# A change to a kernel

A Trainium2 kernel in Tile. Each change is traced through the code before it is run; then its result is given, and at the end why.

## The reference

~~~python
import math
import jax, jax.numpy as jnp
from jax import lax
import numpy as np
D_MODEL = 1024
BATCH = 1
SEQ = 512
DEPTH = 2
N_MIXERS = 2
N_RET = (DEPTH + 1) // 2
N_LRU = DEPTH // 2
RET_HEADS = D_MODEL // 256
RET_DK = 256
RET_DV = 2 * RET_DK
RET_QK_W = RET_HEADS * RET_DK
RET_V_W = RET_HEADS * RET_DV
RET_CHUNK = 128
ROPE_BASE = 10000.0
LRU_WIDTH = 1536
LRU_BLOCK = 256
LRU_BLOCKS = LRU_WIDTH // LRU_BLOCK
LRU_CONV = 4
LRU_C = 8.0
D_FF = ((8 * D_MODEL // 3 + 255) // 256) * 256
NORM_EPS = 1e-6
kernel_name = "hybrid_retention_rglru_sandwich"
def rms_norm(x, g):
    xf = x.astype(jnp.float32)
    y = xf * lax.rsqrt(jnp.mean(xf * xf, axis=-1, keepdims=True) + NORM_EPS)
    return (y * g.astype(jnp.float32)).astype(x.dtype)
def rope(x, pos):
    half = x.shape[-1] // 2
    inv = 1.0 / (ROPE_BASE ** (jnp.arange(half, dtype=jnp.float32) / half))
    ang = pos.astype(jnp.float32)[:, None] * inv[None, :]
    cos = jnp.cos(ang)[None, :, None, :]
    sin = jnp.sin(ang)[None, :, None, :]
    x1, x2 = x[..., :half], x[..., half:]
    return jnp.concatenate([x1 * cos - x2 * sin, x1 * sin + x2 * cos], axis=-1)
def retention_mixer(x, w_in, w_out):
    B, S, _ = x.shape
    H, DK, DV, C = RET_HEADS, RET_DK, RET_DV, RET_CHUNK
    N = S // C
    proj = x @ w_in
    q, k, v, g = jnp.split(proj, [RET_QK_W, 2 * RET_QK_W, 2 * RET_QK_W + RET_V_W], axis=-1)
    pos = jnp.arange(S)
    q = rope(q.reshape(B, S, H, DK).astype(jnp.float32), pos)
    k = rope(k.reshape(B, S, H, DK).astype(jnp.float32), pos) * (DK ** -0.5)
    v = v.reshape(B, S, H, DV).astype(jnp.float32)
    log_gamma = jnp.log1p(-jnp.exp2(-5.0 - jnp.arange(H, dtype=jnp.float32)))
    idx = jnp.arange(C, dtype=jnp.float32)
    rel = idx[:, None] - idx[None, :]
    causal = rel >= 0
    decay = jnp.where(causal[None],
                      jnp.exp(jnp.where(causal, rel, 0.0)[None] * log_gamma[:, None, None]),
                      0.0)
    q_decay = jnp.exp((idx[:, None] + 1.0) * log_gamma[None, :])
    k_decay = jnp.exp((C - 1.0 - idx[:, None]) * log_gamma[None, :])
    chunk_decay = jnp.exp(C * log_gamma)
    qc = q.reshape(B, N, C, H, DK)
    kc = k.reshape(B, N, C, H, DK)
    vc = v.reshape(B, N, C, H, DV)
    scores = jnp.einsum('bnqhd,bnkhd->bnhqk', qc, kc) * decay[None, None]
    intra = jnp.einsum('bnhqk,bnkhe->bnqhe', scores, vc)
    def step(state, inp):
        qi, ki, vi = inp
        out = jnp.einsum('bchd,bhde->bche', qi, state) * q_decay[None, :, :, None]
        state = state * chunk_decay[None, :, None, None] + jnp.einsum(
            'bchd,bche->bhde', ki * k_decay[None, :, :, None], vi)
        return state, out
    state0 = jnp.zeros((B, H, DK, DV), jnp.float32)
    _, inter = lax.scan(step, state0, (qc.transpose(1, 0, 2, 3, 4),
                                       kc.transpose(1, 0, 2, 3, 4),
                                       vc.transpose(1, 0, 2, 3, 4)))
    o = (intra + inter.transpose(1, 0, 2, 3, 4)).reshape(B, S, H, DV)
    mu = jnp.mean(o, axis=-1, keepdims=True)
    oc = o - mu
    o = oc * lax.rsqrt(jnp.mean(oc * oc, axis=-1, keepdims=True) + NORM_EPS)
    o = o.reshape(B, S, RET_V_W).astype(x.dtype) * jax.nn.silu(g)
    return o @ w_out
def rglru_mixer(x, w_in, conv_w, conv_b, gate_w, gate_b, a_param, w_out):
    B, S, _ = x.shape
    proj = x @ w_in
    y_branch, u = jnp.split(proj, 2, axis=-1)
    y_branch = jax.nn.gelu(y_branch, approximate=True)
    u = lax.conv_general_dilated(
        u, conv_w[:, None, :], window_strides=(1,), padding=[(LRU_CONV - 1, 0)],
        dimension_numbers=('NWC', 'WIO', 'NWC'), feature_group_count=LRU_WIDTH) + conv_b
    ub = u.reshape(B, S, LRU_BLOCKS, LRU_BLOCK)
    gates = jnp.einsum('bsnk,gnkj->gbsnj', ub, gate_w) + gate_b[:, None, None]
    gates = jax.nn.sigmoid(gates.astype(jnp.float32)).reshape(2, B, S, LRU_WIDTH)
    r, i = gates[0], gates[1]
    log_a = -LRU_C * r * jax.nn.softplus(-a_param.astype(jnp.float32))
    a = jnp.exp(log_a)
    mult = jnp.sqrt(-jnp.expm1(2.0 * log_a))
    b = mult * (i * u.astype(jnp.float32))
    def combine(lhs, rhs):
        a1, b1 = lhs
        a2, b2 = rhs
        return a1 * a2, a2 * b1 + b2
    _, h = lax.associative_scan(combine, (a, b), axis=1)
    return (h.astype(x.dtype) * y_branch) @ w_out
def swiglu_ffn(x, w_in, w_out):
    gate, up = jnp.split(x @ w_in, 2, axis=-1)
    return (jax.nn.silu(gate) * up) @ w_out
def setup_inputs(seed: int = 0) -> dict:
    key = jax.random.key(seed)
    ks = jax.random.split(key, 16)
    f32 = jnp.float32
    def normal(k, shape, fan_in):
        return jax.random.normal(k, shape, f32) * (fan_in ** -0.5)
    x = jax.random.normal(ks[0], (BATCH, SEQ, D_MODEL), f32)
    ret_w_in = normal(ks[1], (N_RET, D_MODEL, 2 * RET_QK_W + 2 * RET_V_W), D_MODEL)
    ret_w_out = normal(ks[2], (N_RET, RET_V_W, D_MODEL), RET_V_W)
    lru_w_in = normal(ks[3], (N_LRU, D_MODEL, 2 * LRU_WIDTH), D_MODEL)
    lru_conv_w = normal(ks[4], (N_LRU, LRU_CONV, LRU_WIDTH), LRU_CONV)
    lru_conv_b = 0.01 * jax.random.normal(ks[5], (N_LRU, LRU_WIDTH), f32)
    lru_gate_w = normal(ks[6], (N_LRU, 2, LRU_BLOCKS, LRU_BLOCK, LRU_BLOCK), LRU_BLOCK)
    lru_gate_b = 0.01 * jax.random.normal(ks[7], (N_LRU, 2, LRU_BLOCKS, LRU_BLOCK), f32)
    a0 = jax.random.uniform(ks[8], (N_LRU, LRU_WIDTH), f32, minval=0.9, maxval=0.999)
    lru_a_param = jnp.log(a0) - jnp.log1p(-a0)
    lru_w_out = normal(ks[9], (N_LRU, LRU_WIDTH, D_MODEL), LRU_WIDTH)
    norm_g = 1.0 + 0.02 * jax.random.normal(ks[10], (DEPTH, 4, D_MODEL), f32)
    ffn_w_in = normal(ks[11], (DEPTH, D_MODEL, 2 * D_FF), D_MODEL)
    ffn_w_out = normal(ks[12], (DEPTH, D_FF, D_MODEL), D_FF)
    return {"x": x, "ret_w_in": ret_w_in, "ret_w_out": ret_w_out,
            "lru_w_in": lru_w_in, "lru_conv_w": lru_conv_w, "lru_conv_b": lru_conv_b,
            "lru_gate_w": lru_gate_w, "lru_gate_b": lru_gate_b, "lru_a_param": lru_a_param,
            "lru_w_out": lru_w_out, "norm_g": norm_g,
            "ffn_w_in": ffn_w_in, "ffn_w_out": ffn_w_out}
def reference(x, ret_w_in, ret_w_out, lru_w_in, lru_conv_w, lru_conv_b, lru_gate_w,
              lru_gate_b, lru_a_param, lru_w_out, norm_g, ffn_w_in, ffn_w_out):
    for layer in range(DEPTH):
        j = layer // N_MIXERS
        h = rms_norm(x, norm_g[layer, 0])
        if layer % N_MIXERS == 0:
            m = retention_mixer(h, ret_w_in[j], ret_w_out[j])
        else:
            m = rglru_mixer(h, lru_w_in[j], lru_conv_w[j], lru_conv_b[j], lru_gate_w[j],
                            lru_gate_b[j], lru_a_param[j], lru_w_out[j])
        x = x + rms_norm(m, norm_g[layer, 1])
        f = swiglu_ffn(rms_norm(x, norm_g[layer, 2]), ffn_w_in[layer], ffn_w_out[layer])
        x = x + rms_norm(f, norm_g[layer, 3])
    return x
_drawn_inputs = setup_inputs
def setup_inputs(seed=0):
    import zlib
    import numpy as np
    out = dict(_drawn_inputs(seed))
    spreads = {}
    factors = {'lru_gate_b': 22.854}
    for name, (base, spread) in spreads.items():
        noise = np.random.default_rng([zlib.crc32(name.encode()), seed]).standard_normal(out[name].shape)
        drawn = base * np.exp(spread * noise) if base else spread * noise
        out[name] = __import__('jax').numpy.asarray(drawn.astype(out[name].dtype))
    for name, factor in factors.items():
        out[name] = (out[name] * factor).astype(out[name].dtype)
    return out
~~~

## The kernel

This version passes the check below.

~~~python
from contextlib import ExitStack
import numpy as np
import concourse.bass as bass
import concourse.tile as tile
from concourse import mybir
from concourse._compat import with_exitstack
F32 = mybir.dt.float32
F32R = mybir.dt.float32r
I32 = mybir.dt.int32
AF = mybir.ActivationFunctionType
ALU = mybir.AluOpType
P = 128
S = 512
D = 1024
KD = D // P
HEADS = 4
RW = 1536
NB = 6
DFF = 2816
KF = DFF // P
EPS = 1e-6
GAMMA_L0 = -5.0
BIG = 66
WRAW = 3
WBUF = 6
FIRST = 3
FULL = ((0, S),)
HALVES = ((0, S // 2), (S // 2, S))
@with_exitstack
def trunk(ctx: ExitStack, tc: tile.TileContext, t: dict):
    nc = tc.nc
    act, dve, pool, pe = nc.scalar, nc.vector, nc.gpsimd, nc.tensor
    cp = ctx.enter_context(tc.tile_pool(name="cp", bufs=1))
    bp = ctx.enter_context(tc.tile_pool(name="bp", bufs=BIG))
    wp = ctx.enter_context(tc.tile_pool(name="wp", bufs=WBUF))
    sp = ctx.enter_context(tc.tile_pool(name="sp", bufs=2))
    pp = ctx.enter_context(tc.tile_pool(name="pp", bufs=6, space=bass.MemoryType.PSUM))
    def big(name, dt=F32):
        return bp.tile([P, S], dt, tag="big", name=name)
    def acc(name):
        return pp.tile([P, S], F32, tag="acc", name=name)
    def aux(name):
        return pp.tile([P, S], F32, tag="aux", name=name, bufs=2)
    def chunk(src, cols, name):
        raw = wp.tile([P, 1024], F32, tag="raw", name=f"wr_{name}", bufs=WRAW)
        hi = wp.tile([P, 1024], F32R, tag="whi", name=f"wh_{name}")
        lo = wp.tile([P, 1024], F32R, tag="wlo", name=f"wl_{name}")
        nc.sync.dma_start(raw[:, :cols], src)
        act.copy(hi[:, :cols], raw[:, :cols])
        dve.tensor_tensor(lo[:, :cols], raw[:, :cols], hi[:, :cols].bitcast(F32), op=ALU.subtract)
        return hi, lo
    def mm3(out, l, r, first, last):
        (lh, ll), (rh, rl) = l, r
        pe.matmul(out, lhsT=lh, rhs=rh, start=first, stop=False)
        pe.matmul(out, lhsT=lh, rhs=rl, start=False, stop=False)
        pe.matmul(out, lhsT=ll, rhs=rh, start=False, stop=last)
    def weights(name, w, K):
        return [chunk(w[:, c:min(c + 4, K)].rearrange("p k m -> p (k m)"), 256 * (min(c + 4, K) - c), f"{name}_{c}")
                for c in range(0, K, 4)]
    def products(ps, cks, K, X, a, b):
        for c in range(0, K, 4):
            hi, lo = cks[c // 4]
            for m in range(2):
                for k in range(c, min(c + 4, K)):
                    o = (k - c) * 256 + m * P
                    mm3(ps[m][:, a:b], (hi[:, o:o + P], lo[:, o:o + P]),
                        (X[k][0][:, a:b], X[k][1][:, a:b]), k == 0, k == K - 1)
    def groups(names, ws, K, X, spans=FULL):
        cks = [weights(n, w, K) for n, w in zip(names, ws)]
        pss = [[acc(f"ps_{n}_{m}") for m in range(2)] for n in names]
        for a, b in spans:
            for ps, ck in zip(pss, cks):
                products(ps, ck, K, X, a, b)
        return pss
    ident = cp.tile([P, P], F32, name="ident")
    nc.sync.dma_start(ident, t["ident"])
    ones_sq = cp.tile([P, P], F32, name="ones_sq")
    pool.memset(ones_sq, 1.0)
    ng = cp.tile([P, 8, KD], F32, name="ng")
    nc.sync.dma_start(ng, t["norm_g"])
    def rchain(ssq, a, b, n, name, out):
        nt = (b - a) // P
        ps = aux(f"st_{name}_{a}")
        for i in range(nt):
            pe.matmul(ps[:, i:i + 1], lhsT=ssq[:, a + i * P:a + (i + 1) * P], rhs=ones_sq[:, 0:1], start=True, stop=True)
        m = sp.tile([P, 4], F32, tag="m", name=f"m_{name}_{a}")[:, :nt]
        y = sp.tile([P, 4], F32, tag="y", name=f"y_{name}_{a}", bufs=4)[:, :nt]
        ti = sp.tile([P, 4], I32, tag="ti", name=f"ti_{name}_{a}")[:, :nt]
        tm = sp.tile([P, 4], F32, tag="tm", name=f"tm_{name}_{a}")[:, :nt]
        dve.tensor_scalar(out=m, in0=ps[:, :nt], scalar1=1.0 / n, scalar2=EPS, op0=ALU.mult, op1=ALU.add)
        dve.tensor_scalar(out=ti, in0=m.bitcast(I32), scalar1=1, scalar2=None, op0=ALU.logical_shift_right)
        dve.tensor_scalar(out=y.bitcast(I32), in0=ti, scalar1=-1, scalar2=0x5F3759DF, op0=ALU.mult, op1=ALU.add)
        dve.tensor_scalar(out=m, in0=m, scalar1=-0.5, scalar2=None, op0=ALU.mult)
        for _ in range(3):
            dve.tensor_tensor(tm, y, y, op=ALU.mult)
            dve.tensor_tensor(tm, tm, m, op=ALU.mult)
            dve.scalar_tensor_tensor(out=y, in0=tm, scalar=1.5, in1=y, op0=ALU.add, op1=ALU.mult)
        pr = aux(f"rb_{name}_{a}")
        for i in range(nt):
            dg = sp.tile([P, P], F32, tag="dg", name=f"dg_{name}_{a}_{i}", bufs=4)
            dve.tensor_scalar(out=dg, in0=ident, scalar1=y[:, i:i + 1], scalar2=None, op0=ALU.mult)
            pe.matmul(pr[:, i * P:(i + 1) * P], lhsT=ones_sq, rhs=dg, start=True, stop=True)
        if out is not None:
            act.copy(out[:, a:b], pr[:, :b - a])
        return pr, y
    def split(src, name, a=0, b=S, into=None):
        hi, lo = into or (big(f"{name}_hi", F32R), big(f"{name}_lo", F32R))
        act.copy(hi[:, a:b], src[:, a:b])
        dve.tensor_tensor(lo[:, a:b], src[:, a:b], hi[:, a:b].bitcast(F32), op=ALU.subtract)
        return hi, lo
    class Pre:
        def __init__(self, gi, name):
            self.gi, self.name = gi, name
            self.X = [None] * KD
            self.ssq = None
            self.rb = big(f"rb_{name}")
            self.cols = {}
        def add(self, j, x, a, b):
            if self.X[j] is None:
                self.X[j] = (big(f"X{self.name}_{j}h", F32R), big(f"X{self.name}_{j}l", F32R))
            hi, lo = self.X[j]
            g = ng[:, self.gi, j:j + 1]
            act.activation(hi[:, a:b], x[:, a:b], AF.Copy, scale=g)
            dve.scalar_tensor_tensor(out=lo[:, a:b], in0=x[:, a:b], scalar=g, in1=hi[:, a:b].bitcast(F32), op0=ALU.mult, op1=ALU.subtract)
            if j == 0:
                if self.ssq is None:
                    self.ssq = big(f"pssq_{self.name}")
                act.square(self.ssq[:, a:b], x[:, a:b])
            else:
                sq = big(f"psq_{self.name}_{j}_{a}")
                act.square(sq[:, a:b], x[:, a:b])
                pool.tensor_tensor(self.ssq[:, a:b], self.ssq[:, a:b], sq[:, a:b], op=ALU.add)
            if j == KD - 1:
                _, y = rchain(self.ssq, a, b, D, f"pre{self.name}", self.rb)
                for i in range((b - a) // P):
                    self.cols[a // P + i] = y[:, i:i + 1]
    def out_proj(name, w, K, H, gi, x_src, pre, out=None):
        yg = [big(f"y{name}_{j}") for j in range(KD)]
        xs = [None] * KD
        for j in range(KD):
            xs[j] = x_src(j)
        st = big(f"ssq_{name}")
        def tile_done(j, ps, a, b):
            if j == 0:
                act.square(st[:, a:b], ps[:, a:b])
            else:
                sq = big(f"sq_{name}_{j}_{a}")
                act.square(sq[:, a:b], ps[:, a:b])
                dve.tensor_tensor(st[:, a:b], st[:, a:b], sq[:, a:b], op=ALU.add)
            act.activation(yg[j][:, a:b], ps[:, a:b], AF.Copy, scale=ng[:, gi, j:j + 1])
        for g in range(KD // 2):
            last = g == KD // 2 - 1
            cks = weights(f"{name}{g}", w[g], K)
            for a, b in HALVES if last else FULL:
                ps = [acc(f"ps_{name}{g}_{m}_{a}") for m in range(2)]
                products(ps, cks, K, H, a, b)
                for m in range(2):
                    tile_done(2 * g + m, ps[m], a, b)
                if not last:
                    continue
                pr, _ = rchain(st, a, b, D, f"post{name}", None)
                for j in range(KD):
                    dve.tensor_tensor(yg[j][:, a:b], yg[j][:, a:b], pr[:, :b - a], op=ALU.mult)
                    dve.tensor_tensor(yg[j][:, a:b], yg[j][:, a:b], xs[j][:, a:b], op=ALU.add)
                    if pre is not None:
                        pre.add(j, yg[j], a, b)
                    else:
                        nc.sync.dma_start(out[j * P:(j + 1) * P, a:b], yg[j][:, a:b])
        return yg
    pre0 = Pre(0, "r")
    def load_x(j):
        x = big(f"x_{j}")
        nc.sync.dma_start(x, t["x"][j * P:(j + 1) * P])
        return x
    for j in range(KD):
        pre0.add(j, load_x(j), 0, S)
    X = pre0.X
    rb = pre0.rb
    cosr, sinr = big("cosr"), big("sinr")
    for tb, src in ((cosr, "cos"), (sinr, "sin")):
        raw = big(f"{src}_raw")
        nc.sync.dma_start(raw, t[src])
        dve.tensor_tensor(tb, raw, rb, op=ALU.mult)
    def rope(ps, name):
        a, b, c = big(f"{name}_a"), big(f"{name}_b"), big(f"{name}_c")
        dve.tensor_tensor(a, ps[0], cosr, op=ALU.mult)
        dve.tensor_tensor(b, ps[1], sinr, op=ALU.mult)
        dve.tensor_tensor(a, a, b, op=ALU.subtract)
        dve.tensor_tensor(b, ps[0], sinr, op=ALU.mult)
        dve.tensor_tensor(c, ps[1], cosr, op=ALU.mult)
        dve.tensor_tensor(b, b, c, op=ALU.add)
        return split(a, f"{name}1"), split(b, f"{name}2")
    Hf = []
    for h in range(HEADS):
        dec = sp.tile([P, 640], F32, tag="dec", name=f"dec_{h}", bufs=1)
        nc.sync.dma_start(dec, t["decay"][h])
        for ps in groups([f"q{h}"], [t["w_q"][h]], KD, X):
            q = rope(ps, f"q{h}")
        for ps in groups([f"k{h}"], [t["w_k"][h]], KD, X):
            k = rope(ps, f"k{h}")
        pv = [acc(f"pv{h}_{i}") for i in range(4)]
        for c in range(4):
            hi, lo = chunk(t["w_v"][h][:, 2 * c:2 * c + 2].rearrange("p k m -> p (k m)"), 1024, f"v{h}_{c}")
            for i in range(4):
                for kk in range(2):
                    kt = 2 * c + kk
                    mm3(pv[i], (X[kt][0][:, i * P:(i + 1) * P], X[kt][1][:, i * P:(i + 1) * P]),
                        (hi[:, kk * 512:(kk + 1) * 512], lo[:, kk * 512:(kk + 1) * 512]), kt == 0, kt == KD - 1)
        V = []
        for i in range(4):
            vs = big(f"vs{h}_{i}")
            sm = sp.tile([P, 1], F32, tag="sm", name=f"sm{h}_{i}", bufs=4)
            act.activation(vs, pv[i], AF.Copy, scale=pre0.cols[i], accum_out=sm)
            nm = sp.tile([P, 1], F32, tag="nm", name=f"nm{h}_{i}", bufs=4)
            dve.tensor_scalar(out=nm, in0=sm, scalar1=-1.0 / 512, scalar2=None, op0=ALU.mult)
            vh, vl = big(f"v{h}_{i}h", F32R), big(f"v{h}_{i}l", F32R)
            act.activation(vh, vs, AF.Identity, bias=nm)
            dve.scalar_tensor_tensor(out=vl, in0=vs, scalar=nm, in1=vh.bitcast(F32), op0=ALU.add, op1=ALU.subtract)
            V.append((vh, vl))
        Sc = []
        sh = [big(f"s{h}_{i}h", F32R) for i in range(3)]
        sl = [big(f"s{h}_{i}l", F32R) for i in range(3)]
        for i in range(4):
            q0 = min(i * P, 256)
            n = S - q0
            ps = acc(f"psc{h}_{i}")
            for d in range(2):
                mm3(ps[:, :n], (k[d][0][:, i * P:(i + 1) * P], k[d][1][:, i * P:(i + 1) * P]),
                    (q[d][0][:, q0:], q[d][1][:, q0:]), d == 0, d == 1)
            sf = big(f"sf{h}_{i}")
            d0 = P + q0 - i * P
            dve.tensor_tensor(sf[:, :n], ps[:, :n], dec[:, d0:d0 + n], op=ALU.mult)
            o = 256 if i == 3 else 0
            hi, lo = sh[min(i, 2)][:, o:o + n], sl[min(i, 2)][:, o:o + n]
            act.copy(hi, sf[:, :n])
            dve.tensor_tensor(lo, sf[:, :n], hi.bitcast(F32), op=ALU.subtract)
            Sc.append((hi, lo, q0, n))
        sg = []
        for g in range(2):
            for ps in groups([f"g{h}_{g}"], [t["w_g"][2 * h + g]], KD, X):
                for m in range(2):
                    gr = big(f"sg{h}_{2 * g + m}")
                    dve.tensor_tensor(gr, ps[m], rb, op=ALU.mult)
                    act.activation(gr, gr, AF.Silu)
                    sg.append(gr)
        ssq = None
        for e in range(4):
            ps = acc(f"pav{h}_{e}")
            for i in range(4):
                hi, lo, q0, n = Sc[i]
                mm3(ps[:, q0:], (V[i][0][:, e * P:(e + 1) * P], V[i][1][:, e * P:(e + 1) * P]), (hi, lo), i == 0, i == 3)
            sq = big(f"osq{h}_{e}")
            act.square(sq, ps)
            if ssq is None:
                ssq = sq
            else:
                pool.tensor_tensor(ssq, ssq, sq, op=ALU.add)
            dve.tensor_tensor(sg[e], ps, sg[e], op=ALU.mult)
        pr, _ = rchain(ssq, 0, S, 512, f"gn{h}", None)
        for e in range(4):
            dve.tensor_tensor(sg[e], sg[e], pr, op=ALU.mult)
            Hf.append(sg[e])
    H = [split(x, f"Hr{i}") for i, x in enumerate(Hf)]
    pre = Pre(2, "f0")
    x1 = out_proj("ro", t["w_ro"], 16, H, 1, load_x, pre)
    def ffn(layer, pre, x, nxt, out=None):
        X, rb = pre.X, pre.rb
        H = []
        for g0, n in [(0, FIRST)] + [(g, 1) for g in range(FIRST, KF)]:
            gs = range(g0, g0 + n)
            pss = groups([f"fi{layer}_{g}" for g in gs], [t["w_fi"][layer * KF + g] for g in gs], KD, X, HALVES if n > 1 else FULL)
            for g, ps in zip(gs, pss):
                gr, ur = big(f"gr{layer}_{g}"), big(f"ur{layer}_{g}")
                dve.tensor_tensor(gr, ps[0], rb, op=ALU.mult)
                dve.tensor_tensor(ur, ps[1], rb, op=ALU.mult)
                act.activation(gr, gr, AF.Silu)
                dve.tensor_tensor(gr, gr, ur, op=ALU.mult)
                H.append(split(gr, f"Hf{layer}_{g}"))
        return out_proj(f"fo{layer}_", t["w_fo"][4 * layer:4 * layer + 4], KF, H, 4 * layer + 3, lambda j: x[j], nxt, out)
    pre2 = Pre(4, "l")
    x2 = ffn(0, pre, x1, pre2)
    X, rb = pre2.X, pre2.rb
    NT = RW // P
    lv = cp.tile([P, 8, NT], F32, name="lv")
    nc.sync.dma_start(lv, t["lru_v"])
    ab = cp.tile([P, NT], F32, name="ab")
    e = cp.tile([P, NT], F32, name="e")
    s = cp.tile([P, NT], F32, name="s")
    s2 = cp.tile([P, NT], F32, name="s2")
    ap_ = lv[:, 7]
    act.activation(ab, ap_, AF.Abs)
    act.activation(e, ab, AF.Exp, scale=-1.0)
    dve.tensor_scalar(out=s, in0=e, scalar1=2.0, scalar2=None, op0=ALU.add)
    dve.reciprocal(s, s)
    dve.tensor_tensor(s, s, e, op=ALU.mult)
    dve.tensor_tensor(s2, s, s, op=ALU.mult)
    dve.tensor_scalar(out=e, in0=s2, scalar1=2.0 / 17, scalar2=2.0 / 15, op0=ALU.mult, op1=ALU.add)
    for n in (13, 11, 9, 7, 5, 3, 1):
        dve.tensor_tensor(e, e, s2, op=ALU.mult)
        dve.tensor_scalar(out=e, in0=e, scalar1=2.0 / n, scalar2=None, op0=ALU.add)
    dve.tensor_tensor(e, e, s, op=ALU.mult)
    dve.tensor_scalar(out=ab, in0=ap_, scalar1=-1.0, scalar2=0.0, op0=ALU.mult, op1=ALU.max)
    dve.tensor_tensor(e, e, ab, op=ALU.add)
    n8 = cp.tile([P, NT], F32, name="n8")
    p4 = cp.tile([P, NT], F32, name="p4")
    dve.tensor_scalar(out=n8, in0=e, scalar1=-8.0, scalar2=None, op0=ALU.mult)
    dve.tensor_scalar(out=p4, in0=e, scalar1=4.0, scalar2=None, op0=ALU.mult)
    H, GY, U, HS = [None] * NT, {}, {}, {}
    def y_branch(blk, ps):
        for m in range(2):
            ct = 2 * blk + m
            y = big(f"yb{ct}")
            dve.tensor_tensor(y, ps[m], rb, op=ALU.mult)
            act.activation(y, y, AF.Gelu_apprx_tanh)
            GY[ct] = y
    def u_branch(blk, ps):
        for m in range(2):
            ct = 2 * blk + m
            up = sp.tile([P, S + 3], F32, tag="up", name=f"up{ct}")
            pool.memset(up[:, 0:3], 0.0)
            dve.tensor_tensor(up[:, 3:], ps[m], rb, op=ALU.mult)
            u = big(f"u{ct}")
            act.activation(u, up[:, 3:], AF.Identity, bias=lv[:, 4, ct:ct + 1], scale=lv[:, 3, ct:ct + 1])
            for w in range(3):
                dve.scalar_tensor_tensor(out=u, in0=up[:, w:w + S], scalar=lv[:, w, ct:ct + 1], in1=u, op0=ALU.mult, op1=ALU.add)
            U[ct] = (u, split(u, f"us{ct}"))
    def recurrence(blk):
        hi, lo = chunk(t["w_lg"][blk], 1024, f"lg{blk}")
        gates = {}
        for gt in range(2):
            for m in range(2):
                ct = 2 * blk + m
                ps = acc(f"pg{blk}_{gt}_{m}")
                for kk in range(2):
                    o = (kk * 2 + gt) * 256 + m * P
                    mm3(ps, (hi[:, o:o + P], lo[:, o:o + P]), U[2 * blk + kk][1], kk == 0, kk == 1)
                gg = big(f"gate{blk}_{gt}_{m}")
                act.activation(gg, ps, AF.Sigmoid, bias=lv[:, 5 + gt, ct:ct + 1])
                gates[gt, m] = gg
        ws = []
        for m in range(2):
            ct = 2 * blk + m
            w = big(f"w{ct}")
            act.activation(w, gates[0, m], AF.Tanh, scale=p4[:, ct:ct + 1])
            ws.append(w)
        for m in range(2):
            ct = 2 * blk + m
            act.activation(gates[0, m], gates[0, m], AF.Exp, scale=n8[:, ct:ct + 1])
        for m in range(2):
            act.activation(ws[m], ws[m], AF.Sqrt)
        for m in range(2):
            ct = 2 * blk + m
            a, i, w, u = gates[0, m], gates[1, m], ws[m], U[ct][0]
            dve.tensor_tensor(i, i, u, op=ALU.mult)
            dve.scalar_tensor_tensor(out=w, in0=a, scalar=1.0, in1=w, op0=ALU.add, op1=ALU.mult)
            dve.tensor_tensor(i, i, w, op=ALU.mult)
            dve.tensor_tensor_scan(u, a, i, 0.0, op0=ALU.mult, op1=ALU.add)
            HS[ct] = u
    def merge(blk):
        for ct in (2 * blk, 2 * blk + 1):
            dve.tensor_tensor(GY[ct], GY[ct], HS[ct], op=ALU.mult)
            H[ct] = split(GY[ct], f"Hl{ct}")
    for blk, ps in enumerate(groups([f"y{g}" for g in range(FIRST)], [t["w_li"][g] for g in range(FIRST)], KD, X, HALVES)):
        y_branch(blk, ps)
    for blk in range(NB):
        for ps in groups([f"u{blk}"], [t["w_li"][NB + blk]], KD, X):
            u_branch(blk, ps)
        if blk:
            recurrence(blk - 1)
            merge(blk - 1)
        if FIRST <= blk + 2 < NB:
            for ps in groups([f"y{blk + 2}"], [t["w_li"][blk + 2]], KD, X):
                y_branch(blk + 2, ps)
    recurrence(NB - 1)
    merge(NB - 1)
    pre3 = Pre(6, "f1")
    x3 = out_proj("lo", t["w_lo"], NT, H, 5, lambda j: x2[j], pre3)
    ffn(1, pre3, x3, None, t["out"])
def _tiles(w, groups):
    K, M = w.shape
    return np.ascontiguousarray(w.reshape(K // P, P, groups, M // groups).transpose(2, 1, 0, 3))
def _cols(v):
    v = np.asarray(v)
    return np.ascontiguousarray(np.moveaxis(v.reshape(*v.shape[:-1], -1, P), -1, 0))
def kernel(x, ret_w_in, ret_w_out, lru_w_in, lru_conv_w, lru_conv_b, lru_gate_w, lru_gate_b, lru_a_param, lru_w_out, norm_g, ffn_w_in, ffn_w_out):
    import concourse.bacc as bacc
    from concourse.bass_utils import run_bass_kernel_spmd
    f = np.float32
    inv = f(1.0) / (f(10000.0) ** (np.arange(P, dtype=f) / f(P)))
    ang = np.arange(S, dtype=f)[None, :] * inv[:, None]
    lg = np.log1p(-np.exp2(f(GAMMA_L0) - np.arange(HEADS, dtype=f))).astype(np.float64)
    rel = np.arange(640)[None, :] - P - np.arange(P)[:, None]
    decay = np.where(rel >= 0, np.exp(np.maximum(rel, 0)[None] * lg[:, None, None]) / 16.0, 0.0).astype(f)
    wi = np.asarray(ret_w_in)[0]
    fi = np.asarray(ffn_w_in).reshape(2, KD, P, 2, KF, P).transpose(0, 4, 2, 1, 3, 5)
    fo = np.asarray(ffn_w_out)
    lgw = np.asarray(lru_gate_w)[0].reshape(2, NB, 2, P, 256).transpose(1, 3, 2, 0, 4)
    arrays = {
        "x": np.asarray(x)[0].T,
        "w_q": _tiles(wi[:, :1024], 4),
        "w_k": _tiles(wi[:, 1024:2048], 4),
        "w_v": _tiles(wi[:, 2048:4096], 4),
        "w_g": _tiles(wi[:, 4096:], 8),
        "w_ro": _tiles(np.asarray(ret_w_out)[0], 4),
        "w_fi": fi.reshape(2 * KF, P, KD, 256),
        "w_fo": np.concatenate([_tiles(fo[0], 4), _tiles(fo[1], 4)]),
        "w_li": _tiles(np.asarray(lru_w_in)[0], 12),
        "w_lg": lgw.reshape(NB, P, 1024),
        "w_lo": _tiles(np.asarray(lru_w_out)[0], 4),
        "norm_g": _cols(np.asarray(norm_g).reshape(8, D)),
        "lru_v": np.concatenate([_cols(np.asarray(lru_conv_w)[0]), _cols(lru_conv_b), _cols(np.asarray(lru_gate_b)[0].reshape(2, RW)), _cols(lru_a_param)], axis=1),
        "cos": np.cos(ang),
        "sin": np.sin(ang),
        "decay": decay,
        "ident": np.eye(P, dtype=f),
    }
    nc = bacc.Bacc("TRN2", target_bir_lowering=False, num_devices=1)
    ins, t = {}, {}
    for name, a in arrays.items():
        a = np.ascontiguousarray(a)
        ins[f"in_{name}"] = a
        t[name] = nc.dram_tensor(f"in_{name}", a.shape, F32, kind="ExternalInput").ap()
    t["out"] = nc.dram_tensor("out_x", (D, S), F32, kind="ExternalOutput").ap()
    with tile.TileContext(nc) as tc:
        trunk(tc, t)
    r = run_bass_kernel_spmd(nc, [ins], core_ids=[0])
    return np.ascontiguousarray(r.results[0]["out_x"].T)[None]
~~~

## The check

Each version is built for the chip and then run in the instruction-level simulator with its race detector on. The run must end, and the outputs must be finite and agree with the reference within bounds. A version can fail by a data race, a semaphore race, a deadlock, NaN or inf, wrong values, a read of memory that it has not written, or a refusal by the build. The simulator fills memory that was never written with NaN and refuses most reads of bytes that still belong to an earlier tile. Tile gives a tile its slot at its first write; tiles of one tag take their slots in the order in which the code first writes them, while other ready work may be reordered; a deadlock over slots is found when the kernel is built.

## Change 1, to the kernel above

~~~diff
--- before.py
+++ after.py
@@ -1,3 +1,4 @@
+import heapq
 from contextlib import ExitStack
 import numpy as np
 import concourse.bass as bass
@@ -19,10 +20,16 @@
 DFF = 2816
 KF = DFF // P
 EPS = 1e-6
+W_R = 2200
+W_S = 2500
+W_P = 13000
+PRIO = 400
 GAMMA_L0 = -5.0
+LRU_ORDER = [(x[:-1], int(x[-1])) for x in "y0 y1 y2 u0 u1 lg0 u2 lg1 u3 lg2 u4 lg3 y3 u5 lg4 y4 y5 lg5".split()]
 BIG = 66
 WRAW = 3
 WBUF = 6
+AHEAD = 3
 FIRST = 3
 FULL = ((0, S),)
 HALVES = ((0, S // 2), (S // 2, S))
@@ -41,68 +48,116 @@
         return pp.tile([P, S], F32, tag="acc", name=name)
     def aux(name):
         return pp.tile([P, S], F32, tag="aux", name=name, bufs=2)
-    def chunk(src, cols, name):
-        raw = wp.tile([P, 1024], F32, tag="raw", name=f"wr_{name}", bufs=WRAW)
-        hi = wp.tile([P, 1024], F32R, tag="whi", name=f"wh_{name}")
-        lo = wp.tile([P, 1024], F32R, tag="wlo", name=f"wl_{name}")
-        nc.sync.dma_start(raw[:, :cols], src)
-        act.copy(hi[:, :cols], raw[:, :cols])
-        dve.tensor_tensor(lo[:, :cols], raw[:, :cols], hi[:, :cols].bitcast(F32), op=ALU.subtract)
-        return hi, lo
+    order, where, ready = [], {}, {}
+    def plan(name, w, K):
+        for c in range(0, K, 4):
+            n = min(4, K - c)
+            where[name, c] = len(order)
+            order.append((w[:, c:c + n].rearrange("p k m -> p (k m)"), 256 * n, f"{name}_{c}"))
+    def plan_flat(name, parts):
+        for c, src in enumerate(parts):
+            where[name, c] = len(order)
+            order.append((src, 1024, f"{name}_{c}"))
+    def chunk(name, c):
+        i = where[name, c]
+        for j in range(len(ready), min(i + 1 + AHEAD, len(order))):
+            src, cols, nm = order[j]
+            raw = wp.tile([P, 1024], F32, tag="raw", name=f"wr_{nm}", bufs=WRAW)
+            hi = wp.tile([P, 1024], F32R, tag="whi", name=f"wh_{nm}")
+            lo = wp.tile([P, 1024], F32R, tag="wlo", name=f"wl_{nm}")
+            nc.sync.dma_start(raw[:, :cols], src)
+            act.copy(hi[:, :cols], raw[:, :cols])
+            dve.tensor_tensor(lo[:, :cols], raw[:, :cols], hi[:, :cols].bitcast(F32), op=ALU.subtract)
+            ready[j] = hi, lo
+        return ready[i]
+    class Later:
+        def __init__(self):
+            self.now, self.queue, self.n = 0, [], 0
+        def after(self, ns, fn):
+            heapq.heappush(self.queue, (self.now + ns, self.n, fn))
+            self.n += 1
+        def pop(self):
+            due, _, fn = heapq.heappop(self.queue)
+            self.now = max(self.now, due)
+            fn()
+        def step(self, ns):
+            end = self.now + ns
+            while self.queue and self.queue[0][0] <= end:
+                self.pop()
+            self.now = end
+        def until(self, cond):
+            while not cond():
+                self.pop()
+    later = Later()
     def mm3(out, l, r, first, last):
         (lh, ll), (rh, rl) = l, r
         pe.matmul(out, lhsT=lh, rhs=rh, start=first, stop=False)
         pe.matmul(out, lhsT=lh, rhs=rl, start=False, stop=False)
         pe.matmul(out, lhsT=ll, rhs=rh, start=False, stop=last)
-    def weights(name, w, K):
-        return [chunk(w[:, c:min(c + 4, K)].rearrange("p k m -> p (k m)"), 256 * (min(c + 4, K) - c), f"{name}_{c}")
-                for c in range(0, K, 4)]
-    def products(ps, cks, K, X, a, b):
+        later.step(3 * out.shape[-1] * 0.42)
+    def products(ps, name, K, X, a, b):
         for c in range(0, K, 4):
-            hi, lo = cks[c // 4]
+            hi, lo = chunk(name, c)
             for m in range(2):
                 for k in range(c, min(c + 4, K)):
+                    later.until(lambda: X[k] is not None)
                     o = (k - c) * 256 + m * P
                     mm3(ps[m][:, a:b], (hi[:, o:o + P], lo[:, o:o + P]),
                         (X[k][0][:, a:b], X[k][1][:, a:b]), k == 0, k == K - 1)
-    def groups(names, ws, K, X, spans=FULL):
-        cks = [weights(n, w, K) for n, w in zip(names, ws)]
+    def group(name, X):
+        ps = [acc(f"ps_{name}_{m}") for m in range(2)]
+        products(ps, name, KD, X, 0, S)
+        return ps
+    def first_groups(names, pre, done):
         pss = [[acc(f"ps_{n}_{m}") for m in range(2)] for n in names]
-        for a, b in spans:
-            for ps, ck in zip(pss, cks):
-                products(ps, ck, K, X, a, b)
-        return pss
+        for i, (a, b) in enumerate(HALVES):
+            later.until(lambda: pre.there > i)
+            for k, (ps, n) in enumerate(zip(pss, names)):
+                products(ps, n, KD, pre.X, a, b)
+                if i == 1 and k < len(names) - 1:
+                    pass
+        later.until(lambda: pre.scaled > 1)
+        for k, ps in enumerate(pss):
+            done(k, ps)
     ident = cp.tile([P, P], F32, name="ident")
-    nc.sync.dma_start(ident, t["ident"])
+    nc.gpsimd.dma_start(ident, t["ident"])
     ones_sq = cp.tile([P, P], F32, name="ones_sq")
     pool.memset(ones_sq, 1.0)
     ng = cp.tile([P, 8, KD], F32, name="ng")
-    nc.sync.dma_start(ng, t["norm_g"])
-    def rchain(ssq, a, b, n, name, out):
+    nc.scalar.dma_start(ng, t["norm_g"])
+    def rchain(ssq, a, b, n, name, then, wait):
         nt = (b - a) // P
-        ps = aux(f"st_{name}_{a}")
-        for i in range(nt):
-            pe.matmul(ps[:, i:i + 1], lhsT=ssq[:, a + i * P:a + (i + 1) * P], rhs=ones_sq[:, 0:1], start=True, stop=True)
-        m = sp.tile([P, 4], F32, tag="m", name=f"m_{name}_{a}")[:, :nt]
-        y = sp.tile([P, 4], F32, tag="y", name=f"y_{name}_{a}", bufs=4)[:, :nt]
-        ti = sp.tile([P, 4], I32, tag="ti", name=f"ti_{name}_{a}")[:, :nt]
-        tm = sp.tile([P, 4], F32, tag="tm", name=f"tm_{name}_{a}")[:, :nt]
-        dve.tensor_scalar(out=m, in0=ps[:, :nt], scalar1=1.0 / n, scalar2=EPS, op0=ALU.mult, op1=ALU.add)
-        dve.tensor_scalar(out=ti, in0=m.bitcast(I32), scalar1=1, scalar2=None, op0=ALU.logical_shift_right)
-        dve.tensor_scalar(out=y.bitcast(I32), in0=ti, scalar1=-1, scalar2=0x5F3759DF, op0=ALU.mult, op1=ALU.add)
-        dve.tensor_scalar(out=m, in0=m, scalar1=-0.5, scalar2=None, op0=ALU.mult)
-        for _ in range(3):
-            dve.tensor_tensor(tm, y, y, op=ALU.mult)
-            dve.tensor_tensor(tm, tm, m, op=ALU.mult)
-            dve.scalar_tensor_tensor(out=y, in0=tm, scalar=1.5, in1=y, op0=ALU.add, op1=ALU.mult)
-        pr = aux(f"rb_{name}_{a}")
-        for i in range(nt):
-            dg = sp.tile([P, P], F32, tag="dg", name=f"dg_{name}_{a}_{i}", bufs=4)
-            dve.tensor_scalar(out=dg, in0=ident, scalar1=y[:, i:i + 1], scalar2=None, op0=ALU.mult)
-            pe.matmul(pr[:, i * P:(i + 1) * P], lhsT=ones_sq, rhs=dg, start=True, stop=True)
-        if out is not None:
-            act.copy(out[:, a:b], pr[:, :b - a])
-        return pr, y
+        def sums():
+            ps = aux(f"st_{name}_{a}")
+            for i in range(nt):
+                pe.matmul(ps[:, i:i + 1], lhsT=ssq[:, a + i * P:a + (i + 1) * P], rhs=ones_sq[:, 0:1], start=True, stop=True)
+            m = sp.tile([P, 4], F32, tag="m", name=f"m_{name}_{a}")[:, :nt]
+            y = sp.tile([P, 4], F32, tag="y", name=f"y_{name}_{a}", bufs=4)[:, :nt]
+            ti = sp.tile([P, 4], I32, tag="ti", name=f"ti_{name}_{a}")[:, :nt]
+            tm = sp.tile([P, 4], F32, tag="tm", name=f"tm_{name}_{a}")[:, :nt]
+            with tc.high_priority(offset=PRIO):
+                dve.tensor_scalar(out=m, in0=ps[:, :nt], scalar1=1.0 / n, scalar2=EPS, op0=ALU.mult, op1=ALU.add)
+                dve.tensor_scalar(out=ti, in0=m.bitcast(I32), scalar1=1, scalar2=None, op0=ALU.logical_shift_right)
+                dve.tensor_scalar(out=y.bitcast(I32), in0=ti, scalar1=-1, scalar2=0x5F3759DF, op0=ALU.mult, op1=ALU.add)
+                dve.tensor_scalar(out=m, in0=m, scalar1=-0.5, scalar2=None, op0=ALU.mult)
+                cs = [(y[:, i:i + 1], m[:, i:i + 1], tm[:, i:i + 1]) for i in range(nt)]
+                for _ in range(3):
+                    for y1, m1, t1 in cs:
+                        dve.tensor_scalar(out=t1, in0=y1, scalar1=y1, scalar2=m1, op0=ALU.mult, op1=ALU.mult)
+                    for y1, m1, t1 in cs:
+                        dve.scalar_tensor_tensor(out=y1, in0=t1, scalar=1.5, in1=y1, op0=ALU.add, op1=ALU.mult)
+                dgs = []
+                for i in range(nt):
+                    dg = sp.tile([P, P], F32, tag="dg", name=f"dg_{name}_{a}_{i}", bufs=4)
+                    dve.tensor_scalar(out=dg, in0=ident, scalar1=y[:, i:i + 1], scalar2=None, op0=ALU.mult)
+                    dgs.append(dg)
+            def spread():
+                pr = aux(f"rb_{name}_{a}")
+                for i in range(nt):
+                    pe.matmul(pr[:, i * P:(i + 1) * P], lhsT=ones_sq, rhs=dgs[i], start=True, stop=True)
+                then(pr, y)
+            later.after(W_R, spread)
+        later.after(wait, sums)
     def split(src, name, a=0, b=S, into=None):
         hi, lo = into or (big(f"{name}_hi", F32R), big(f"{name}_lo", F32R))
         act.copy(hi[:, a:b], src[:, a:b])
@@ -115,6 +170,7 @@
             self.ssq = None
             self.rb = big(f"rb_{name}")
             self.cols = {}
+            self.there = self.scaled = 0
         def add(self, j, x, a, b):
             if self.X[j] is None:
                 self.X[j] = (big(f"X{self.name}_{j}h", F32R), big(f"X{self.name}_{j}l", F32R))
@@ -131,34 +187,30 @@
                 act.square(sq[:, a:b], x[:, a:b])
                 pool.tensor_tensor(self.ssq[:, a:b], self.ssq[:, a:b], sq[:, a:b], op=ALU.add)
             if j == KD - 1:
-                _, y = rchain(self.ssq, a, b, D, f"pre{self.name}", self.rb)
-                for i in range((b - a) // P):
-                    self.cols[a // P + i] = y[:, i:i + 1]
-    def out_proj(name, w, K, H, gi, x_src, pre, out=None):
+                def then(pr, y):
+                    act.copy(self.rb[:, a:b], pr[:, :b - a])
+                    for i in range((b - a) // P):
+                        self.cols[a // P + i] = y[:, i:i + 1]
+                    self.scaled += 1
+                self.there += 1
+                rchain(self.ssq, a, b, D, f"pre{self.name}", then, W_P)
+    def out_proj(name, K, H, gi, x_src, pre, out=None):
         yg = [big(f"y{name}_{j}") for j in range(KD)]
         xs = [None] * KD
         for j in range(KD):
             xs[j] = x_src(j)
         st = big(f"ssq_{name}")
         def tile_done(j, ps, a, b):
-            if j == 0:
-                act.square(st[:, a:b], ps[:, a:b])
-            else:
-                sq = big(f"sq_{name}_{j}_{a}")
-                act.square(sq[:, a:b], ps[:, a:b])
-                dve.tensor_tensor(st[:, a:b], st[:, a:b], sq[:, a:b], op=ALU.add)
-            act.activation(yg[j][:, a:b], ps[:, a:b], AF.Copy, scale=ng[:, gi, j:j + 1])
-        for g in range(KD // 2):
-            last = g == KD // 2 - 1
-            cks = weights(f"{name}{g}", w[g], K)
-            for a, b in HALVES if last else FULL:
-                ps = [acc(f"ps_{name}{g}_{m}_{a}") for m in range(2)]
-                products(ps, cks, K, H, a, b)
-                for m in range(2):
-                    tile_done(2 * g + m, ps[m], a, b)
-                if not last:
-                    continue
-                pr, _ = rchain(st, a, b, D, f"post{name}", None)
+            with tc.high_priority(offset=PRIO):
+                if j == 0:
+                    act.square(st[:, a:b], ps[:, a:b])
+                else:
+                    sq = big(f"sq_{name}_{j}_{a}")
+                    act.square(sq[:, a:b], ps[:, a:b])
+                    dve.tensor_tensor(st[:, a:b], st[:, a:b], sq[:, a:b], op=ALU.add)
+                act.activation(yg[j][:, a:b], ps[:, a:b], AF.Copy, scale=ng[:, gi, j:j + 1])
+        def finish(a, b):
+            def then(pr, _):
                 for j in range(KD):
                     dve.tensor_tensor(yg[j][:, a:b], yg[j][:, a:b], pr[:, :b - a], op=ALU.mult)
                     dve.tensor_tensor(yg[j][:, a:b], yg[j][:, a:b], xs[j][:, a:b], op=ALU.add)
@@ -166,21 +218,54 @@
                         pre.add(j, yg[j], a, b)
                     else:
                         nc.sync.dma_start(out[j * P:(j + 1) * P, a:b], yg[j][:, a:b])
+            rchain(st, a, b, D, f"post{name}", then, W_S)
+        n_full = KD // 2 - (2 if K <= 12 else 1)
+        for g in range(n_full):
+            ps = [acc(f"ps_{name}{g}_{m}") for m in range(2)]
+            products(ps, f"{name}{g}", K, H, 0, S)
+            for m in range(2):
+                tile_done(2 * g + m, ps[m], 0, S)
+        for a, b in HALVES:
+            for g in range(n_full, KD // 2):
+                ps = [acc(f"ps_{name}{g}_{m}_{a}") for m in range(2)]
+                products(ps, f"{name}{g}", K, H, a, b)
+                for m in range(2):
+                    tile_done(2 * g + m, ps[m], a, b)
+            finish(a, b)
         return yg
     pre0 = Pre(0, "r")
-    def load_x(j):
+    def load_x(j, again=True):
         x = big(f"x_{j}")
-        nc.sync.dma_start(x, t["x"][j * P:(j + 1) * P])
+        (nc.gpsimd if again else nc.scalar).dma_start(x, t["x"][j * P:(j + 1) * P])
         return x
     for j in range(KD):
-        pre0.add(j, load_x(j), 0, S)
+        pre0.add(j, load_x(j, False), 0, S)
     X = pre0.X
     rb = pre0.rb
     cosr, sinr = big("cosr"), big("sinr")
-    for tb, src in ((cosr, "cos"), (sinr, "sin")):
-        raw = big(f"{src}_raw")
-        nc.sync.dma_start(raw, t[src])
-        dve.tensor_tensor(tb, raw, rb, op=ALU.mult)
+    for h in range(HEADS):
+        plan(f"q{h}", t["w_q"][h], KD)
+        plan(f"k{h}", t["w_k"][h], KD)
+        plan_flat(f"v{h}", [t["w_v"][h][:, 2 * c:2 * c + 2].rearrange("p k m -> p (k m)") for c in range(4)])
+        for g in range(2):
+            plan(f"g{h}_{g}", t["w_g"][2 * h + g], KD)
+    for g in range(4):
+        plan(f"ro{g}", t["w_ro"][g], 16)
+    for g in range(KF):
+        plan(f"fi0_{g}", t["w_fi"][g], KD)
+    for g in range(4):
+        plan(f"fo0_{g}", t["w_fo"][g], KF)
+    for kind, g in LRU_ORDER:
+        if kind == "lg":
+            plan_flat(f"lg{g}", [t["w_lg"][g]])
+        else:
+            plan(f"{kind}{g}", t["w_li"][g + (NB if kind == "u" else 0)], KD)
+    for g in range(4):
+        plan(f"lo{g}", t["w_lo"][g], 12)
+    for g in range(KF):
+        plan(f"fi1_{g}", t["w_fi"][KF + g], KD)
+    for g in range(4):
+        plan(f"fo1_{g}", t["w_fo"][4 + g], KF)
     def rope(ps, name):
         a, b, c = big(f"{name}_a"), big(f"{name}_b"), big(f"{name}_c")
         dve.tensor_tensor(a, ps[0], cosr, op=ALU.mult)
@@ -190,17 +275,25 @@
         dve.tensor_tensor(c, ps[1], cosr, op=ALU.mult)
         dve.tensor_tensor(b, b, c, op=ALU.add)
         return split(a, f"{name}1"), split(b, f"{name}2")
-    Hf = []
+    Hf, H = [], [None] * 16
     for h in range(HEADS):
         dec = sp.tile([P, 640], F32, tag="dec", name=f"dec_{h}", bufs=1)
-        nc.sync.dma_start(dec, t["decay"][h])
-        for ps in groups([f"q{h}"], [t["w_q"][h]], KD, X):
-            q = rope(ps, f"q{h}")
-        for ps in groups([f"k{h}"], [t["w_k"][h]], KD, X):
-            k = rope(ps, f"k{h}")
+        nc.gpsimd.dma_start(dec, t["decay"][h])
+        psq = group(f"q{h}", X)
+        if h:
+            q = rope(psq, f"q{h}")
+        psk = group(f"k{h}", X)
+        if not h:
+            later.until(lambda: pre0.scaled)
+            for tb, src in ((cosr, "cos"), (sinr, "sin")):
+                raw = big(f"{src}_raw")
+                nc.gpsimd.dma_start(raw, t[src])
+                dve.tensor_tensor(tb, raw, rb, op=ALU.mult)
+            q = rope(psq, f"q{h}")
+        k = rope(psk, f"k{h}")
         pv = [acc(f"pv{h}_{i}") for i in range(4)]
         for c in range(4):
-            hi, lo = chunk(t["w_v"][h][:, 2 * c:2 * c + 2].rearrange("p k m -> p (k m)"), 1024, f"v{h}_{c}")
+            hi, lo = chunk(f"v{h}", c)
             for i in range(4):
                 for kk in range(2):
                     kt = 2 * c + kk
@@ -237,12 +330,14 @@
             Sc.append((hi, lo, q0, n))
         sg = []
         for g in range(2):
-            for ps in groups([f"g{h}_{g}"], [t["w_g"][2 * h + g]], KD, X):
-                for m in range(2):
-                    gr = big(f"sg{h}_{2 * g + m}")
-                    dve.tensor_tensor(gr, ps[m], rb, op=ALU.mult)
-                    act.activation(gr, gr, AF.Silu)
-                    sg.append(gr)
+            for m, ps in enumerate(group(f"g{h}_{g}", X)):
+                gr = big(f"sg{h}_{2 * g + m}")
+                dve.tensor_tensor(gr, ps, rb, op=ALU.mult)
+                act.activation(gr, gr, AF.Silu)
+                sg.append(gr)
+        if h == HEADS - 1:
+            for i in range(12):
+                H[i] = split(Hf[i], f"Hr{i}")
         ssq = None
         for e in range(4):
             ps = acc(f"pav{h}_{e}")
@@ -256,33 +351,35 @@
             else:
                 pool.tensor_tensor(ssq, ssq, sq, op=ALU.add)
             dve.tensor_tensor(sg[e], ps, sg[e], op=ALU.mult)
-        pr, _ = rchain(ssq, 0, S, 512, f"gn{h}", None)
-        for e in range(4):
-            dve.tensor_tensor(sg[e], sg[e], pr, op=ALU.mult)
-            Hf.append(sg[e])
-    H = [split(x, f"Hr{i}") for i, x in enumerate(Hf)]
+        def then(pr, _, sg=sg, h=h):
+            for e in range(4):
+                dve.tensor_tensor(sg[e], sg[e], pr, op=ALU.mult)
+                Hf.append(sg[e])
+                if h == HEADS - 1:
+                    H[4 * h + e] = split(sg[e], f"Hr{4 * h + e}")
+        rchain(ssq, 0, S, 512, f"gn{h}", then, W_S)
     pre = Pre(2, "f0")
-    x1 = out_proj("ro", t["w_ro"], 16, H, 1, load_x, pre)
+    x1 = out_proj("ro", 16, H, 1, load_x, pre)
     def ffn(layer, pre, x, nxt, out=None):
         X, rb = pre.X, pre.rb
         H = []
-        for g0, n in [(0, FIRST)] + [(g, 1) for g in range(FIRST, KF)]:
-            gs = range(g0, g0 + n)
-            pss = groups([f"fi{layer}_{g}" for g in gs], [t["w_fi"][layer * KF + g] for g in gs], KD, X, HALVES if n > 1 else FULL)
-            for g, ps in zip(gs, pss):
-                gr, ur = big(f"gr{layer}_{g}"), big(f"ur{layer}_{g}")
-                dve.tensor_tensor(gr, ps[0], rb, op=ALU.mult)
-                dve.tensor_tensor(ur, ps[1], rb, op=ALU.mult)
-                act.activation(gr, gr, AF.Silu)
-                dve.tensor_tensor(gr, gr, ur, op=ALU.mult)
-                H.append(split(gr, f"Hf{layer}_{g}"))
-        return out_proj(f"fo{layer}_", t["w_fo"][4 * layer:4 * layer + 4], KF, H, 4 * layer + 3, lambda j: x[j], nxt, out)
+        def done(g, ps):
+            gr, ur = big(f"gr{layer}_{g}"), big(f"ur{layer}_{g}")
+            dve.tensor_tensor(gr, ps[0], rb, op=ALU.mult)
+            dve.tensor_tensor(ur, ps[1], rb, op=ALU.mult)
+            act.activation(gr, gr, AF.Silu)
+            dve.tensor_tensor(gr, gr, ur, op=ALU.mult)
+            H.append(split(gr, f"Hf{layer}_{g}"))
+        first_groups([f"fi{layer}_{g}" for g in range(FIRST)], pre, done)
+        for g in range(FIRST, KF):
+            done(g, group(f"fi{layer}_{g}", X))
+        return out_proj(f"fo{layer}_", KF, H, 4 * layer + 3, lambda j: x[j], nxt, out)
     pre2 = Pre(4, "l")
     x2 = ffn(0, pre, x1, pre2)
     X, rb = pre2.X, pre2.rb
     NT = RW // P
     lv = cp.tile([P, 8, NT], F32, name="lv")
-    nc.sync.dma_start(lv, t["lru_v"])
+    nc.gpsimd.dma_start(lv, t["lru_v"])
     ab = cp.tile([P, NT], F32, name="ab")
     e = cp.tile([P, NT], F32, name="e")
     s = cp.tile([P, NT], F32, name="s")
@@ -325,7 +422,7 @@
                 dve.scalar_tensor_tensor(out=u, in0=up[:, w:w + S], scalar=lv[:, w, ct:ct + 1], in1=u, op0=ALU.mult, op1=ALU.add)
             U[ct] = (u, split(u, f"us{ct}"))
     def recurrence(blk):
-        hi, lo = chunk(t["w_lg"][blk], 1024, f"lg{blk}")
+        hi, lo = chunk(f"lg{blk}", 0)
         gates = {}
         for gt in range(2):
             for m in range(2):
@@ -360,22 +457,22 @@
         for ct in (2 * blk, 2 * blk + 1):
             dve.tensor_tensor(GY[ct], GY[ct], HS[ct], op=ALU.mult)
             H[ct] = split(GY[ct], f"Hl{ct}")
-    for blk, ps in enumerate(groups([f"y{g}" for g in range(FIRST)], [t["w_li"][g] for g in range(FIRST)], KD, X, HALVES)):
-        y_branch(blk, ps)
-    for blk in range(NB):
-        for ps in groups([f"u{blk}"], [t["w_li"][NB + blk]], KD, X):
-            u_branch(blk, ps)
-        if blk:
-            recurrence(blk - 1)
-            merge(blk - 1)
-        if FIRST <= blk + 2 < NB:
-            for ps in groups([f"y{blk + 2}"], [t["w_li"][blk + 2]], KD, X):
-                y_branch(blk + 2, ps)
-    recurrence(NB - 1)
-    merge(NB - 1)
+    first_groups([f"y{g}" for g in range(FIRST)], pre2, y_branch)
+    for kind, blk in LRU_ORDER[FIRST:]:
+        if kind == "y":
+            y_branch(blk, group(f"y{blk}", X))
+        elif kind == "u":
+            u_branch(blk, group(f"u{blk}", X))
+        else:
+            recurrence(blk)
+            if 2 * blk in GY:
+                merge(blk)
+        if kind == "y" and 2 * blk in HS:
+            merge(blk)
     pre3 = Pre(6, "f1")
-    x3 = out_proj("lo", t["w_lo"], NT, H, 5, lambda j: x2[j], pre3)
+    x3 = out_proj("lo", NT, H, 5, lambda j: x2[j], pre3)
     ffn(1, pre3, x3, None, t["out"])
+    later.until(lambda: not later.queue)
 def _tiles(w, groups):
     K, M = w.shape
     return np.ascontiguousarray(w.reshape(K // P, P, groups, M // groups).transpose(2, 1, 0, 3))
@@ -422,6 +519,7 @@
         t[name] = nc.dram_tensor(f"in_{name}", a.shape, F32, kind="ExternalInput").ap()
     t["out"] = nc.dram_tensor("out_x", (D, S), F32, kind="ExternalOutput").ap()
     with tile.TileContext(nc) as tc:
-        trunk(tc, t)
+        with tc.manual_schedule(engines={mybir.EngineType.PE, mybir.EngineType.SP}):
+            trunk(tc, t)
     r = run_bass_kernel_spmd(nc, [ins], core_ids=[0])
     return np.ascontiguousarray(r.results[0]["out_x"].T)[None]
~~~

### Trace

1. The diff, in order.
- Constants `W_R`, `W_S`, `W_P`, `PRIO`, `AHEAD`, `LRU_ORDER`; `heapq`.
- `chunk` becomes a planned stream over tags `raw` (3), `whi`/`wlo` (6 each), with 3 chunks of lookahead.
- `Later`: a build-time clock of deferred closures, stepped by `mm3`.
- `products`, `group`, `first_groups` replace `weights`/`groups`, on tag `acc` (6 banks).
- `rchain` splits into `sums` and `spread`: tags `aux` (2 banks), `m`, `y`, `ti`, `tm`, `dg`; per-column Newton.
- `Pre` gains `there`/`scaled`; `out_proj` gains `finish`; for K<=12 the last two groups run in halves.
- Small DMAs move to gpsimd/scalar; cos/sin scaling and `rope` of q0 move later.
- At h=3, `H[0..11]` are split early and `H[12..15]` in `then`.
- LRU order changes; final drain; PE and SP follow manual order.

2. Keys. Does every `chunk(name, c)` find its plan? `plan` uses c=0,4,8..., as `products` does; `plan_flat` uses 0..3 for v and 0 for lg. `out_proj` forms `ro0`, `fo0_0`, `lo0`, matching. K=22 gives 256*2=512 columns for c=20, and k-c is at most 1 there, so o reaches 384, ending at 512. `LRU_ORDER` drives both plan and use, after y0 y1 y2 in `first_groups`. Names close.

3. Reuse of weight slots. `first_groups` reads six chunks, 0..5, twice. At chunk 5 of the first half the loop has already traced loads 6, 7, 8, whose hi/lo slots belong to 0, 1, 2. Can half two read overwritten bytes, or lock up? The copies for 6..8 wait for release of 0..2, which depends on all accessors, including the later half-two matmuls. Those need only 0..5, already present. ACT and DVE are not in manual order, so other ready work passes the waiting copies. SP can fill raw 6..8, then stalls at raw 9, and half two needs nothing from it. The last fo group has 6 chunks, lo g2+g3 has 3+3, ro has 4: none exceeds six. The output DMAs on SP come after the final chunk. No cycle.

4. Callback order. Pre0: q0 costs 16*645=10321 ns, so `sums` fires in k0 near 13000 and `spread` near 15200, before k0 ends near 20642. `until(pre0.scaled)` stands before cos/sin, `rope`, V's `pre0.cols` and the g groups, so `rb` and cols have a writer first. q0 and k0 hold 4 acc banks; pv2 and pv3 wait for rope, whose PE input precedes pv in PE order.

5. Retention heads. Is `Hf` twelve long when h=3 splits it? gn2 needs 2500+2200 ns after pav2, and q3 alone steps 10321. Yes. In ro, `H[12]` may be None, but `until(lambda: X[k] is not None)` is tested per k, and gn3 is queued or done. `sg=sg, h=h` are bound at definition, so no late-binding mix-up.

6. Post/pre chains around an fo. Let T be the end of half a of the last group. `sums` a at T+2500, `spread` a at T+4700, where `pre.add` is traced. Half b is 44*322=about 14200 ns; `sums` b falls at T+16700, pre a `sums` at T+17700, `spread` b at T+18900, pre a `spread` at T+19900. Could in-order PE meet a `sums` whose big tiles need H slots held by later matmuls? H 44 + yg 8 + x 8 + st 1 = 61, and X adds 16, above 66. The X writes must wait for H. But half b precedes pre a `sums` and `sums` b on PE, and half b itself needs no new big tile. H[0..3] release after its first chunk, then X, the psq tiles and sq b proceed. For ro, half b is 32*322=10300 ns, so T+17700 is again after it. For lo, half b is about 15456 ns, and H is only 24 tiles. This closes.

7. Big tag elsewhere. FFN before g=20: H 40 + X 16 + x 8 + rb 1 = 65. gr20 makes 66; ur20 waits for an X slot. Group 21 on PE reads only X and takes two other acc banks, so X is freed. At h=3: X 16 + 3 + Hf 12 + V 8 + S 6 + sg 4 = 49, and the X reads precede the last gr, so 24 split tiles, each pair releasing one Hf, fit. LRU near lg4: H 16, X/x/rb 25, U 12, gates and w 6 = 59. Fits.

8. Aux and dg. Two aux banks: each st is released by one DVE read, each rb by `act.copy`, by eight DVE multiplies of yg or, in the retention heads, by four of sg, already written; no reader waits on later PE work. At most two half chains are pending between `sums` and `spread`, 2+2 dg tiles in 4 slots. The `y` of pre0 lives until V of h=3; gn0..gn2 use the rest and gn3 is traced after that V.

9. Accumulation. Callbacks place matmuls inside an open group, but in an aux bank. Per the Trainium skill's PSUM page, `first_mm` clears bits only in its own bank, not data. Half b's start clears bits of half a, already complete. Aux columns are single-matmul groups. Safe.

10. Numbers. `tensor_scalar(t1, y1, y1, m1, mult, mult)` is y*y*(-m/2), then (t+1.5)*y: the same Newton step. [P,1] fp32 scalars of one dtype are allowed by the Trainium skill's VectorE page. y1 and m1 are written before they are read.

11. `first_groups`. `there > i` guarantees both `X` halves are traced before use; `scaled > 1` guarantees both `rb` halves before `done`. Six acc banks are held, aux stays separate. Previous `ps` b banks need sq b, which step 6 frees.

12. LRU merges: lg0..lg2 merge at once (y0..y2 exist); lg3 precedes y3 and merges at y3; lg4 at y4; y5 precedes lg5, merged at lg5. All 12 H entries are set once. `xs` for later layers are final, since `scaled > 1` has passed. The last `until` drains the output chain, and `pop` never meets an empty queue because each condition has its closure queued.

13. New DMAs. ident, decay, x and lru_v are plain fp32 copies, legal from gpsimd or scalar; their readers are tracked by Tile.

14. Forecast. The riskiest access is the second-half read of chunks whose slots the lookahead has claimed, together with the in-order pre `sums`. It is closed by release depending on all accessors and by `W_P = 13000` placing `sums` after half b. No fault survives; the remaining doubt is how manual scheduling meets full slots. A pass is expected.

Verdict before the run: it passes the check (chance of passing: 82 in 100).

### Result

The version passed the check.

## Why change 1 passed

A near version produced NaN or inf:

~~~text
output 0 (1, 512, 1024): relative error nan (under 2e-2 is asked for); farthest at (0, 256, 0): nan for 0.8849291801452637; 262144 of 524288 elements are not finite
~~~

From that version to this one (the hunks that bear on the fault; 11 others are left out):

~~~diff
--- before.py
+++ after.py
@@ -469,4 +473,5 @@
     x3 = out_proj("lo", NT, H, 5, lambda j: x2[j], pre3)
     ffn(1, pre3, x3, None, t["out"])
+    later.until(lambda: not later.queue)
 def _tiles(w, groups):
     K, M = w.shape
~~~

The place most easily broken is the end of the kernel. `rchain` no longer emits anything itself: it queues `sums`, which queues `spread`, and only the callback's `then` contains `nc.sync.dma_start(out[j * P:(j + 1) * P, a:b], ...)`. Queued closures run only from `mm3`, through `later.step`, or from `later.until`.

In the last `out_proj`, the first half's chain is served by the second half's products: 44 calls of about 322.6 ns make about 14190 ns, against 2500 + 2200. After `finish(256, 512)` no `mm3` follows. The added line `later.until(lambda: not later.queue)` pops `sums`, then the `spread` it pushes, so the eight second-half stores are traced.

The near version lacks that line. Its message fits exactly: the place it names as farthest is `(0, 256, 0)`, the first element of position 256, and 262144 of 524288 elements is 256 positions times 1024 features. These outputs were never stored, and the simulator's fill for unwritten memory is NaN. The other 11 differing hunks are not printed and were not run separately; the missing drain by itself accounts for the missing stores for positions 256 to 511. The deciding rule, that a queued closure emits nothing until popped, comes from the code; the NaN fill comes from the stated check.

On a chip. No chip run of this version is shown, and a pass in the simulator leaves that open.

The trace in hindsight. The forecast was right. Step 12 decided it with "The last `until` drains the output chain", though in one clause and without the half-output loss that the line prevents. Recounted: step 6's half b is 44 × 322.56 = 14193 ns and pre a `sums` falls at T + 4700 + 13000 = T + 17700; step 4's q0 costs about 10322 ns. Step 14 names the weight lookahead and `W_P` as riskiest; the near run points to the final drain. The pass settles, in the simulator, step 14's doubt on manual scheduling with full slots.

To carry over. When emission is moved into deferred callbacks driven by later work, follow the callbacks queued after the last driver call and find the line that drains them, including callbacks pushed by callbacks, before the output stores are counted as present.
